# Timing of the pre-norm scale against the first evacuations of the next block, for both column halves

A Trainium2 kernel in Tile, reviewed for correctness before it was run.

## The reference

~~~python
import math
import jax, jax.numpy as jnp
from jax import lax
import numpy as np
D_MODEL = 1024
BATCH = 1
SEQ = 512
DEPTH = 2
DEC_BATCH = 8
DEC_SEQ = 4
PAST_LEN = 4096
PAGE_SIZE = 128
N_MIXERS = 2
N_GLA_LAYERS = (DEPTH + 1) // 2
N_S5_LAYERS = DEPTH // 2
GLA_HEADS = 4
GLA_DK = D_MODEL // 2 // GLA_HEADS
GLA_DV = D_MODEL // GLA_HEADS
GLA_QK = GLA_HEADS * GLA_DK
GLA_V = GLA_HEADS * GLA_DV
GLA_GATE_RANK = 16
GLA_GATE_TAU = 16.0
GLA_CHUNK = 64
GLA_IN = 2 * GLA_QK + 2 * GLA_V + GLA_GATE_RANK
S5_GROUP = 16
S5_GROUPS = D_MODEL // S5_GROUP
S5_STATE = 64
D_FF = 4 * D_MODEL
EPS = 1e-6
kernel_name = "gla_s5_interleaved_decoder_step"
def _rmsnorm(x, g):
    xf = x.astype(jnp.float32)
    y = xf * lax.rsqrt(jnp.mean(xf * xf, axis=-1, keepdims=True) + EPS)
    return (y * g.astype(jnp.float32)).astype(x.dtype)
def _gla_chunked(q, k, v, g, h0):
    b_, l_ = q.shape[0], q.shape[1]
    c = math.gcd(l_, GLA_CHUNK)
    n = l_ // c
    def chunks(t):
        return t.astype(jnp.float32).reshape(b_, n, c, GLA_HEADS, t.shape[-1]).transpose(1, 0, 3, 2, 4)
    q, k, v, g = chunks(q), chunks(k), chunks(v), chunks(g)
    bcum = jnp.cumsum(g, axis=3)
    b_last = bcum[..., -1:, :]
    b_ref = bcum[..., c // 2:c // 2 + 1, :]
    q_in = q * jnp.exp(bcum - b_ref)
    k_in = k * jnp.exp(b_ref - bcum)
    mask = jnp.tril(jnp.ones((c, c), dtype=bool))
    att = jnp.where(mask, jnp.einsum('nbhtk,nbhsk->nbhts', q_in, k_in), 0.0)
    o_intra = jnp.einsum('nbhts,nbhsv->nbhtv', att, v)
    u = jnp.einsum('nbhsk,nbhsv->nbhkv', k * jnp.exp(b_last - bcum), v)
    decay = jnp.exp(b_last[..., 0, :])
    def step(h, inp):
        d, uu = inp
        return d[..., None] * h + uu, h
    h_final, h_prev = lax.scan(step, h0.astype(jnp.float32), (decay, u))
    o_inter = jnp.einsum('nbhtk,nbhkv->nbhtv', q * jnp.exp(bcum), h_prev)
    o = (o_intra + o_inter).transpose(1, 0, 3, 2, 4).reshape(b_, l_, GLA_HEADS, GLA_DV)
    return o, h_final
def _gla_mixer(xn, h0, w_in, w_gate_up, b_gate, g_head, w_out):
    b_, l_, _ = xn.shape
    proj = xn @ w_in
    q, k, v, r, gl = jnp.split(proj, [GLA_QK, 2 * GLA_QK, 2 * GLA_QK + GLA_V, 2 * GLA_QK + 2 * GLA_V], axis=-1)
    gk = jax.nn.log_sigmoid((gl @ w_gate_up + b_gate).astype(jnp.float32)) / GLA_GATE_TAU
    q = q.reshape(b_, l_, GLA_HEADS, GLA_DK) * (GLA_DK ** -0.5)
    k = k.reshape(b_, l_, GLA_HEADS, GLA_DK)
    v = v.reshape(b_, l_, GLA_HEADS, GLA_DV)
    gk = gk.reshape(b_, l_, GLA_HEADS, GLA_DK)
    o, h = _gla_chunked(q, k, v, gk, h0)
    o = _rmsnorm(o, g_head.reshape(GLA_HEADS, GLA_DV)).reshape(b_, l_, GLA_V).astype(xn.dtype)
    o = o * jax.nn.silu(r)
    return o @ w_out, h.astype(h0.dtype)
def _s5_mixer(xn, h0_re, h0_im, w_in, a_re, a_im, log_step, b_re, b_im, c_re, c_im, d_skip, w_glu_a, w_glu_b):
    b_, l_, _ = xn.shape
    u = (xn @ w_in).astype(jnp.float32)
    ug = u.reshape(b_, l_, S5_GROUPS, S5_GROUP)
    ar, ai = a_re.astype(jnp.float32), a_im.astype(jnp.float32)
    dt = jnp.exp(log_step.astype(jnp.float32))[:, None]
    mag = jnp.exp(ar * dt)
    lam_re, lam_im = mag * jnp.cos(ai * dt), mag * jnp.sin(ai * dt)
    nr, ni = lam_re - 1.0, lam_im
    den = ar * ar + ai * ai
    z_re = (nr * ar + ni * ai) / den
    z_im = (ni * ar - nr * ai) / den
    br, bi = b_re.astype(jnp.float32), b_im.astype(jnp.float32)
    bb_re = z_re[..., None] * br - z_im[..., None] * bi
    bb_im = z_re[..., None] * bi + z_im[..., None] * br
    bu_re = jnp.einsum('blgc,gpc->lbgp', ug, bb_re)
    bu_im = jnp.einsum('blgc,gpc->lbgp', ug, bb_im)
    h0r, h0i = h0_re.astype(jnp.float32), h0_im.astype(jnp.float32)
    bu_re = bu_re.at[0].add(lam_re * h0r - lam_im * h0i)
    bu_im = bu_im.at[0].add(lam_re * h0i + lam_im * h0r)
    lam_re_t = jnp.broadcast_to(lam_re, (l_, 1, S5_GROUPS, S5_STATE))
    lam_im_t = jnp.broadcast_to(lam_im, (l_, 1, S5_GROUPS, S5_STATE))
    def combine(e1, e2):
        a1r, a1i, b1r, b1i = e1
        a2r, a2i, b2r, b2i = e2
        return (a1r * a2r - a1i * a2i,
                a1r * a2i + a1i * a2r,
                a2r * b1r - a2i * b1i + b2r,
                a2r * b1i + a2i * b1r + b2i)
    _, _, h_re, h_im = lax.associative_scan(combine, (lam_re_t, lam_im_t, bu_re, bu_im), axis=0)
    y = (jnp.einsum('lbgp,gcp->blgc', h_re, c_re.astype(jnp.float32))
         - jnp.einsum('lbgp,gcp->blgc', h_im, c_im.astype(jnp.float32))).reshape(b_, l_, D_MODEL)
    y = y + d_skip.astype(jnp.float32) * u
    z = jax.nn.gelu(y).astype(xn.dtype)
    out = (z @ w_glu_a) * jax.nn.sigmoid(z @ w_glu_b)
    return out, h_re[-1].astype(h0_re.dtype), h_im[-1].astype(h0_im.dtype)
def _trunk(x, gla_h0, s5_h0_re, s5_h0_im, prm):
    gla_states, s5_re, s5_im = [], [], []
    for i in range(DEPTH):
        j = i // N_MIXERS
        h = _rmsnorm(x, prm['g_pre_mix'][i])
        if i % N_MIXERS == 0:
            m, st = _gla_mixer(h, gla_h0[j], prm['gla_w_in'][j], prm['gla_w_gate_up'][j], prm['gla_b_gate'][j],
                               prm['gla_g_head'][j], prm['gla_w_out'][j])
            gla_states.append(st)
        else:
            m, sr, si = _s5_mixer(h, s5_h0_re[j], s5_h0_im[j], prm['s5_w_in'][j], prm['s5_a_re'][j], prm['s5_a_im'][j],
                                  prm['s5_log_step'][j], prm['s5_b_re'][j], prm['s5_b_im'][j], prm['s5_c_re'][j],
                                  prm['s5_c_im'][j], prm['s5_d'][j], prm['s5_w_glu_a'][j], prm['s5_w_glu_b'][j])
            s5_re.append(sr)
            s5_im.append(si)
        x = x + _rmsnorm(m, prm['g_post_mix'][i])
        h = _rmsnorm(x, prm['g_pre_mlp'][i])
        f = jnp.square(jax.nn.relu(h @ prm['w_up'][i])) @ prm['w_down'][i]
        x = x + _rmsnorm(f, prm['g_post_mlp'][i])
    return x, jnp.stack(gla_states), jnp.stack(s5_re), jnp.stack(s5_im)
def setup_inputs(seed: int = 0) -> dict:
    key = jax.random.key(seed)
    ks = jax.random.split(key, 32)
    nrm = lambda k, shape, s: jax.random.normal(k, shape, jnp.float32) * s
    n_idx = jnp.arange(S5_STATE, dtype=jnp.float32)
    return {
        'x_prompt': nrm(ks[0], (BATCH, SEQ, D_MODEL), 1.0),
        'x_sample': nrm(ks[1], (DEC_BATCH, DEC_SEQ, D_MODEL), 1.0),
        'state_gla': nrm(ks[2], (N_GLA_LAYERS, DEC_BATCH, GLA_HEADS, GLA_DK, GLA_DV), 0.5),
        'state_s5_re': nrm(ks[3], (N_S5_LAYERS, DEC_BATCH, S5_GROUPS, S5_STATE), 0.1),
        'state_s5_im': nrm(ks[4], (N_S5_LAYERS, DEC_BATCH, S5_GROUPS, S5_STATE), 0.1),
        'g_pre_mix': 1.0 + nrm(ks[5], (DEPTH, D_MODEL), 0.02),
        'g_post_mix': 1.0 + nrm(ks[6], (DEPTH, D_MODEL), 0.02),
        'g_pre_mlp': 1.0 + nrm(ks[7], (DEPTH, D_MODEL), 0.02),
        'g_post_mlp': 1.0 + nrm(ks[8], (DEPTH, D_MODEL), 0.02),
        'w_up': nrm(ks[9], (DEPTH, D_MODEL, D_FF), D_MODEL ** -0.5),
        'w_down': nrm(ks[10], (DEPTH, D_FF, D_MODEL), D_FF ** -0.5),
        'gla_w_in': nrm(ks[11], (N_GLA_LAYERS, D_MODEL, GLA_IN), D_MODEL ** -0.5),
        'gla_w_gate_up': nrm(ks[12], (N_GLA_LAYERS, GLA_GATE_RANK, GLA_QK), GLA_GATE_RANK ** -0.5),
        'gla_b_gate': nrm(ks[13], (N_GLA_LAYERS, GLA_QK), 0.1),
        'gla_g_head': 1.0 + nrm(ks[14], (N_GLA_LAYERS, GLA_V), 0.02),
        'gla_w_out': nrm(ks[15], (N_GLA_LAYERS, GLA_V, D_MODEL), GLA_V ** -0.5),
        's5_w_in': nrm(ks[16], (N_S5_LAYERS, D_MODEL, D_MODEL), D_MODEL ** -0.5),
        's5_a_re': -0.5 + nrm(ks[17], (N_S5_LAYERS, S5_GROUPS, S5_STATE), 0.01),
        's5_a_im': jnp.pi * n_idx + nrm(ks[18], (N_S5_LAYERS, S5_GROUPS, S5_STATE), 0.01),
        's5_log_step': jax.random.uniform(ks[19], (N_S5_LAYERS, S5_GROUPS), jnp.float32, math.log(1e-3), math.log(1e-1)),
        's5_b_re': nrm(ks[20], (N_S5_LAYERS, S5_GROUPS, S5_STATE, S5_GROUP), (2 * S5_GROUP) ** -0.5),
        's5_b_im': nrm(ks[21], (N_S5_LAYERS, S5_GROUPS, S5_STATE, S5_GROUP), (2 * S5_GROUP) ** -0.5),
        's5_c_re': nrm(ks[22], (N_S5_LAYERS, S5_GROUPS, S5_GROUP, S5_STATE), S5_STATE ** -0.5),
        's5_c_im': nrm(ks[23], (N_S5_LAYERS, S5_GROUPS, S5_GROUP, S5_STATE), S5_STATE ** -0.5),
        's5_d': nrm(ks[24], (N_S5_LAYERS, D_MODEL), 1.0),
        's5_w_glu_a': nrm(ks[25], (N_S5_LAYERS, D_MODEL, D_MODEL), D_MODEL ** -0.5),
        's5_w_glu_b': nrm(ks[26], (N_S5_LAYERS, D_MODEL, D_MODEL), D_MODEL ** -0.5),
    }
def reference(x_prompt, x_sample, state_gla, state_s5_re, state_s5_im, g_pre_mix, g_post_mix, g_pre_mlp, g_post_mlp,
              w_up, w_down, gla_w_in, gla_w_gate_up, gla_b_gate, gla_g_head, gla_w_out, s5_w_in, s5_a_re, s5_a_im,
              s5_log_step, s5_b_re, s5_b_im, s5_c_re, s5_c_im, s5_d, s5_w_glu_a, s5_w_glu_b):
    prm = {
        'g_pre_mix': g_pre_mix, 'g_post_mix': g_post_mix, 'g_pre_mlp': g_pre_mlp, 'g_post_mlp': g_post_mlp,
        'w_up': w_up, 'w_down': w_down,
        'gla_w_in': gla_w_in, 'gla_w_gate_up': gla_w_gate_up, 'gla_b_gate': gla_b_gate,
        'gla_g_head': gla_g_head, 'gla_w_out': gla_w_out,
        's5_w_in': s5_w_in, 's5_a_re': s5_a_re, 's5_a_im': s5_a_im, 's5_log_step': s5_log_step,
        's5_b_re': s5_b_re, 's5_b_im': s5_b_im, 's5_c_re': s5_c_re, 's5_c_im': s5_c_im, 's5_d': s5_d,
        's5_w_glu_a': s5_w_glu_a, 's5_w_glu_b': s5_w_glu_b,
    }
    b_p = x_prompt.shape[0]
    gla0 = jnp.zeros((N_GLA_LAYERS, b_p, GLA_HEADS, GLA_DK, GLA_DV), x_prompt.dtype)
    s50 = jnp.zeros((N_S5_LAYERS, b_p, S5_GROUPS, S5_STATE), x_prompt.dtype)
    y_prompt, gla_prompt, s5_re_prompt, s5_im_prompt = _trunk(x_prompt, gla0, s50, s50, prm)
    y_sample, gla_sample, s5_re_sample, s5_im_sample = _trunk(x_sample, state_gla, state_s5_re, state_s5_im, prm)
    return (y_prompt, y_sample, gla_prompt, gla_sample, s5_re_prompt, s5_im_prompt, s5_re_sample, s5_im_sample)
_drawn_inputs = setup_inputs
def setup_inputs(seed=0):
    import zlib
    import numpy as np
    out = dict(_drawn_inputs(seed))
    spreads = {}
    factors = {'g_post_mix': 2.937,
     'g_pre_mlp': 3.235,
     'g_post_mlp': 10.748,
     'gla_g_head': 3.673,
     's5_a_re': 66.626,
     's5_c_re': 2.795,
     's5_c_im': 2.749}
    for name, (base, spread) in spreads.items():
        noise = np.random.default_rng([zlib.crc32(name.encode()), seed]).standard_normal(out[name].shape)
        drawn = base * np.exp(spread * noise) if base else spread * noise
        out[name] = __import__('jax').numpy.asarray(drawn.astype(out[name].dtype))
    for name, factor in factors.items():
        out[name] = (out[name] * factor).astype(out[name].dtype)
    return out
~~~

## The kernel before

This version passed the check below.

Parts that the change does not touch are left out, as marked.

~~~python
from collections import defaultdict
from contextlib import ExitStack
import numpy as np
import concourse.bass as bass
import concourse.tile as tile
from concourse import mybir
F32 = mybir.dt.float32
F32R = mybir.dt.float32r
I32 = mybir.dt.int32
AF = mybir.ActivationFunctionType
OP = mybir.AluOpType
PSUM = bass.MemoryType.PSUM
DRAM = bass.MemoryType.DRAM
D = 1024
KD = D // 128
NS, NP = 32, 512
NT = NS + NP
HALF = [(0, 288), (288, 544)]
NH, DV = 4, 256
EPS = 1e-6
MAGIC = 12582912.0
C_ID, C_ONE, C_TRI, C_END = 0, 128, 256, 384
V_PRE, V_POST, V_MPRE, V_MPOST, V_HEAD, V_GATE, V_EPS, V_END = 0, 16, 32, 48, 64, 72, 76, 77
RING, RAW, LEAD = 5, 3, 9
LANDS = 3
QUAD = [(i, h) for h in (0, 1) for i in range(4)]
BIG = [(i, h) for h in (0, 1) for i in range(8)]
WID = 5
S5IN = [(i, h) for h in (0, 1) for i in range(WID)] + [(i, h) for i in range(WID, 8) for h in (0, 1)]
Q, B = (4, QUAD), (8, BIG)
MLP = [B, Q, Q] + [Q, Q, Q, Q] * 2 + [Q, Q, B]
PLAN = [Q] * 6 + [B] + MLP + [(8, S5IN)] + [Q, Q, B] + MLP
BY_DMA = {*range(32, 40), 96, 97, *range(120, 128)}
EXTRA_FROM = (6, 6 + len(MLP), 8 + len(MLP))
def f32(ap):
    return ap.bitcast(F32)
SL = (5,6)
POSTV = 1
BEATS = {5:(-2,),6:(-1,),7:(),8:(0,1),9:(2,),10:(3,4),11:(5,),12:(6,7),13:(8,),14:(9,10),15:(11,)}
Z_LOAD = {5:(0,),7:(1,),15:(5,),17:(6,),19:(7,)}
Z_LOAD_LAST = {12:(2,3),14:(4,)}
Z_CAST = {6:(0,),8:(1,),13:(2,3),15:(4,),16:(5,),18:(6,),20:(7,)}
Z_LOW = {12:(0,1),14:(2,3),16:(4,),17:(5,),19:(6,),21:(7,)}
ZB = 7
MODE = 1
LAG = 3
FB = 20
OS = (1,2)
LT = 1
DD = (4,3)
DK = (0,0)
PK = (0,1)
PV = (2,3,4,5,6,7)
PO = ((2,3),(3,4),(4,5),(0,2),(5,7),(7,8))
HL = (0,0)
NW = 3
NQ = 2
LH = 5
PG = ("00","11","10")
GA = (2, (4, 11), 9, ((5, 8, 9, 10), (11, 12, 13, 14)), 6, 4)
HS = 1
XD = (1,5)
L9 = 0
NZ = 2
LW = {1:7,6:8,7:9,8:10,9:11,10:12,11:13,12:14,13:15}
PL = 0
class Builder:
    def __init__(self, tc, io):
        self.tc, self.nc, self.io = tc, tc.nc, io
        self.jobs = 0
        self.after = defaultdict(list)
        self.before_evac = defaultdict(list)
        self.mid = defaultdict(list)
        self.hold, self.held = set(), []
        self.n_tiles = io["w"].shape[0]
        self.raw, self.wh, self.wl = {}, {}, {}
        self.is_cast, self.late = set(), []
        self.tile0 = 0
        self.plan()
        self.dve_ks = 1
        self.bg = []
        self.dve_win = None
        self.part = {}
    def load_raw(self, t):
        if t < self.n_tiles and t not in BY_DMA:
            r = self.p_raw.tile([128, KD, 128], F32, tag="raw", name="raw")
            self.nc.sync.dma_start(r, self.io["w"][t].rearrange("p (k m) -> p k m", k=KD))
            self.raw[t] = r
    def split_w(self, t, part=None, cast_only=False):
        if part is None:
            self.split_w(t, 0)
            self.split_w(t, 1)
            return
        if part in ("high", "low"):
            if not cast_only:
                (self.load_high if part == "high" else self.add_low)(t)
            return
        nc = self.nc
        r = self.raw[t]
        if part == 0 and (t, 0) not in self.is_cast:
            pool = self.p_x if self.in_x[t] else self.p_w
            self.wh[t] = pool.tile([128, KD, 128], F32R, tag="wh", name="wh")
            self.wl[t] = pool.tile([128, KD, 128], F32R, tag="wl", name="wl")
        h, l = self.wh[t], self.wl[t]
        d = self.dve_ks if self.dve_win is None else self.dve_win
        a, b, c = part * 4, part * 4 + d, part * 4 + 4
        if (t, part) not in self.is_cast:
            nc.scalar.activation(h[:, a:c], r[:, a:c], AF.Copy)
        if cast_only:
            self.is_cast.add((t, part))
            return
        if b > a:
            nc.vector.tensor_sub(l[:, a:b], r[:, a:b], f32(h[:, a:b]))
        if c > b:
            nc.gpsimd.tensor_sub(l[:, b:c], r[:, b:c], f32(h[:, b:c]))
        if part:
            del self.raw[t]
            self.load_raw(self.raw_after(t))
    def raw_after(self, t):
        ts = [u for u in range(t + 1, self.n_tiles + RAW) if u not in BY_DMA]
        return ts[RAW - 1]
    def source(self, t):
        return self.io["w"][t].rearrange("p (k m) -> p k m", k=KD)
    def load_high(self, t):
        pool = self.p_x if self.in_x[t] else self.p_w
        self.wh[t], self.wl[t] = (pool.tile([128, KD, 128], F32R, tag=n, name=n) for n in ("wh", "wl"))
        self.nc.gpsimd.dma_start(self.wh[t], self.source(t))
    def add_low(self, t):
        self.nc.scalar.activation(self.wl[t], f32(self.wh[t]), AF.Copy, scale=-1.0)
        self.nc.gpsimd.dma_start(self.wl[t], self.source(t), accum_op=OP.add)
    def plan(self):
        first, last, self.in_x = {}, {}, {}
        j = t = 0
        opened = 0
        ready = {}
        for b, (n, order) in enumerate(PLAN):
            if b in EXTRA_FROM:
                opened = j
            for i, _ in order:
                first.setdefault(t + i, j)
                last[t + i] = j
                j += 1
            for i in range(n):
                self.in_x[t + i] = order is BIG and i >= 4
                ready[t + i] = opened if self.in_x[t + i] else 0
            t += n
        assert t == self.n_tiles
        slots = {False: [0] * RING, True: [0] * 4}
        self.split_at = defaultdict(list)
        at = 0
        for t in range(self.n_tiles):
            free = slots[self.in_x[t]]
            soon = free.pop(0) + 1
            if t in BY_DMA:
                soon = max(soon, ready[t], first[t] - 3 * LANDS)
                self.split_at[soon].append((t, "high"))
                self.split_at[soon + LANDS].append((t, "low"))
                assert soon + 2 * LANDS < first[t], t
            elif t > 3:
                soon = max(soon, ready[t], first[t] - LEAD)
                at = max(soon, min(at + 2, first[t] - 5))
                assert at < first[t], t
                self.split_at[at].append((t, 0))
                self.split_at[min(at + 1, first[t] - 1)].append((t, 1))
            free.append(last[t])
        self.wjob = 0
        self.block = 0
        self.flat = [(b, h) for b, (_, order) in enumerate(PLAN) for _, h in order]
    def bank(self, name):
        self.n_banks += 1
        if not self.apart and self.n_banks % 2:
            return self.held_bank()
        return self.p_ps.tile([128, 512], F32, tag="bank", name=name)
    def held_bank(self):
        return self.p_held.tile([128, 512], F32, tag="held", name="held")
    def job(self, t, hf, hi, lo, evac):
        c0, c1 = HALF[hf]
        n = c1 - c0
        for u in self.split_at.pop(self.wjob, []):
            self.split_w(*u)
        self.wjob += 1
        if (t, hf) not in self.part:
            self.part[t, hf] = [self.held_bank() if self.apart else self.bank("mm"), 0]
        if self.jobs in self.mid:
            self.advance(t, hf, hi, lo, KD - 1)
            for f in self.mid.pop(self.jobs):
                f()
        self.advance(t, hf, hi, lo, KD)
        ps, _ = self.part.pop((t, hf))
        self.finish(ps[:, :n], evac)
    def advance(self, t, hf, hi, lo, k1, free=False):
        c0, c1 = HALF[hf]
        if (t, hf) not in self.part:
            self.part[t, hf] = [self.bank("mm") if free else self.held_bank(), 0]
        ps, k0 = self.part[t, hf]
        wh, wl = self.wh[t], self.wl[t]
        ps = ps[:, :c1 - c0]
        cols = lambda v, k: v[:, k, c0:c1]
        if len(hi.shape) == 4:
            ps = ps.rearrange("p (t c) -> p t c", t=4)
            cols = lambda v, k: v[:, k, :, c0 // 4:c1 // 4]
        for k in range(k0, k1):
            for i, (a, b) in enumerate(((wh, hi), (wh, lo), (wl, hi))):
                self.nc.tensor.matmul(ps, a[:, k], cols(b, k),
                                      start=(k == 0 and i == 0), stop=(k == KD - 1 and i == 2))
        self.part[t, hf][1] = max(k0, k1)
    def open_banks(self, ctx):
        self.p_ps, self.p_held = (ctx.enter_context(self.tc.tile_pool(name=n, bufs=4, space=PSUM)) for n in ("ps", "held"))
        self.apart, self.n_banks = False, 0
    def run_block(self, hi, lo, evac, between=None):
        n, order = PLAN[self.block]
        self.block += 1
        t = self.tile0
        self.tile0 += n
        for k, (i, hf) in enumerate(order):
            if between and k == len(order) // 2:
                between()
            self.job(t + i, hf, hi, lo, lambda ps, i=i, hf=hf: evac(i, hf, ps))
        for i in range(n):
            del self.wh[t + i], self.wl[t + i]
    def finish(self, ps, evac):
        j = self.jobs
        if self.bg:
            for u in self.split_at.get(self.wjob, []):
                self.split_w(*u, cast_only=True)
        if j in self.hold:
            self.held.append((ps, evac))
        else:
            for f in self.before_evac.pop(j, []):
                f()
            for p, e in self.held:
                e(p)
            self.held.clear()
            evac(ps)
        for f in self.after.pop(j, []):
            f()
        if self.bg:
            for f in self.bg.pop(0):
                f()
        for f in self.late:
            f()
        self.late.clear()
        self.jobs += 1
    def defer(self, n, f):
        self.after[self.jobs + n].append(f)
    def col_sums(self, s, n):
        ps = self.bank("sums")
        self.nc.tensor.matmul(ps[:, :n], self.cst[:, C_ONE:C_ONE + 128], s, start=True, stop=True)
        return ps[:, :n]
    def rsqrt(self, ps, n, scale, out):
        nc = self.nc
        y = self.bank("ny") if self.apart else self.p_t.tile([128, 288], F32, tag="ny", name="ny", bufs=1)
        a = self.p_t.tile([128, 288], F32, tag="na", name="na", bufs=1)
        v, y, a = out, y[:, :n], a[:, :n]
        nc.scalar.activation(y, ps, AF.Abs_reciprocal_sqrt, scale=scale, bias=self.vec[:, V_EPS:V_EPS + 1])
# ... lines 256 to 272 left out
    def squares(self, n):
        if self.apart:
            return self.bank("sq")[:, :n]
        return self.p_t.tile([128, 288], F32, tag="sq", name="sq", bufs=5)[:, :n]
# ... lines 277 to 302 left out
    def post(self, hf, g_post, g_pre, sink=None):
# ... lines 304 to 306 left out
        R = {}
        def start():
            r = self.p_t.tile([128, 288], F32, tag="rp", name="rp", bufs=1)
# ... lines 310 to 323 left out
        def high(ks):
# ... lines 325 to 327 left out
            for k in ks:
                q = self.p_t.tile([128, 288], F32, tag="sq", name="sq", bufs=5)[:, :n] if k else self.S2[hf][:, :n]
# ... lines 330 to 357 left out
        if g_pre is not None:
            late = HL[hf]
            self.hold.update(range(self.jobs + gap, self.jobs + gap + late))
            self.before_evac[self.jobs + gap + late].append(lambda: self.pre_scale(hf))
    def mlp(self, g_post, g_next, sink=None, after_first=None, before_last=None):
        nc = self.nc
        hh = self.p_p.tile([128, KD, NT], F32R, tag="Hh", name="hh")
        hl = self.p_p.tile([128, KD, NT], F32R, tag="Hl", name="hl")
        def up(m, hf, ps):
            c0, c1 = HALF[hf]
            n = c1 - c0
            r = self.p_t.tile([128, 288], F32, tag="r", name="r", bufs=3)
# ... lines 370 to 412 left out
    def last_done(self, m, g, sink):
# ... lines 414 to 418 left out
        S = self.S1[1][:, :n]
# ... lines 420 to 426 left out
        q = self.p_t.tile([128, 288], F32, tag="sq", name="sq", bufs=5)[:, :n]
# ... lines 428 to 430 left out
        r = self.p_t.tile([128, 288], F32, tag="rp", name="rp", bufs=1)[:, :n]
# ... lines 432 to 442 left out
    def gla(self, ctx):
        nc, io = self.nc, self.io
        g = ctx.enter_context(self.tc.tile_pool(name="gla", bufs=1))
        self.G = g
        self.att = [g.tile([128, 2, 128], F32, name=f"att{i}") for i in (0, 1)]
        self.att_s = g.tile([32, 32], F32, name="att_s")
# ... lines 449 to 451 left out
        ghi = self.p_p.tile([128, 8, NT], F32, tag="Hh", name="ghi")
        glo = self.p_p.tile([128, 8, NT], F32, tag="Hl", name="glo")
        self.bc, self.E, self.az = ghi[:, 0:4], glo[:, 0:4], glo[:, 4:8]
        self.par = [ghi[:, 4:8], self.az]
        self.glT = g.tile([96, NT], F32R, name="glT")
        self.reset = g.tile([128, NT], F32, name="reset")
# ... lines 458 to 463 left out
        msk = g.tile([128, 160], I32, name="msk")
        bmk = g.tile([96, 8], F32, name="bmk")
        self.msk, self.bmk = msk, bmk
        early = self.p_p.tile([128, KD * NT], F32R, tag="acc", name="early")
# ... lines 468 to 507 left out
        def gl_job(hf):
# ... lines 509 to 514 left out
            def evac(ps):
                r = self.p_t.tile([128, 288], F32, tag="sq", name="gr", bufs=5)[:96, :n]
# ... lines 517 to 550 left out
        def r_evac(q, i, hf, ps):
# ... lines 552 to 554 left out
            r = self.p_t.tile([128, 288], F32, tag="r", name="r", bufs=3)
# ... lines 556 to 562 left out
        def split_og(m, hf):
            if not og:
                og["h"] = self.p_p.tile([128, KD, NT], F32R, tag="Hh", name="ogh")
                og["l"] = self.p_p.tile([128, KD, NT], F32R, tag="Hl", name="ogl")
# ... lines 567 to 573 left out
    def open_acc(self):
        self.acc = self.p_p.tile([128, KD, NT], F32, tag="acc", name="acc")
# ... lines 576 to 583 left out
    def load_state(self, h):
        self.state = self.G.tile([128, 8, DV], F32, tag="S", name="S")
# ... lines 586 to 608 left out
    def head_gates(self, h, hf):
# ... lines 610 to 631 left out
        dec = self.G.tile([128, 4 + 8], F32, tag="dec", name="dec", bufs=2)
        d2 = self.G.tile([128, 2], F32, tag="d2", name="d2", bufs=2)
# ... lines 634 to 643 left out
        x = self.G.tile([128, 2, 2, 64], F32, tag="qkx", name="qkx")
# ... lines 645 to 657 left out
        if hf == 0:
            par = self.par[h % 2]
            self.v3 = self.G.tile([128, 3, 3, 32], F32, tag="v3", name="v3")
            nc.gpsimd.tensor_copy(self.v3[:, 0:2], par[:, 0:2, None, 0:NS].to_broadcast([128, 2, 3, 32]))
            nc.gpsimd.tensor_copy(self.v3[:, 2], e4[:, None, 0:NS].to_broadcast([128, 3, 32]))
    def head(self, h):
# ... lines 664 to 666 left out
        J = self.jobs
# ... lines 668 to 671 left out
        def turn(hf):
            vk = self.G.tile([128, 2, 384], F32, tag="vk", name="vk")
# ... lines 674 to 687 left out
        def turn_s():
# ... lines 689 to 693 left out
            vk3 = self.G.tile([96, 384], F32R, tag="vk3", name="vk3")
            vs = self.G.tile([32, DV], F32, tag="vs", name="vs")
            km = self.G.tile([96, 8, 128], F32R, tag="km", name="km")
# ... lines 697 to 704 left out
        def out(hf, s):
# ... lines 706 to 715 left out
            new = self.G.tile([128, DV], F32, tag="h", name="h", bufs=2)
# ... lines 717 to 734 left out
        def state_s(b0):
            vk3, _, km = st["s"]
            dec = self.hg[h, 0][0]
            for b in (b0, b0 + 2):
# ... lines 739 to 741 left out
                for i in (0, 1):
                    S = st["S"][:, b + i]
# ... lines 744 to 755 left out
        def norm(hf):
# ... lines 757 to 759 left out
            r = self.p_t.tile([128, 288], F32, tag="rp", name="rp", bufs=1)
# ... lines 761 to 782 left out
    def s5_prepare(self, ctx):
        nc, io = self.nc, self.io
        p = ctx.enter_context(self.tc.tile_pool(name="s5p", bufs=1))
        V, G = nc.vector, nc.gpsimd
        sm = p.tile([128, 27, 32], F32, name="sm")
# ... lines 788 to 790 left out
        ldc = p.tile([128, 2, 32, 16], F32, name="ldc")
        tmp = p.tile([128, 320], F32, name="tmp")
        dsk = p.tile([32, 32], F32, name="dsk")
        iota = p.tile([128, 128], F32, name="iota")
        lp = p.tile([128, 2, 32, 5], F32, name="lp")
        eye = self.cst[0:32, C_ID:C_ID + 32]
        same = p.tile([32, 2, 16], F32, name="same")
        kk = p.tile([32, 2, 128], F32, name="kk")
        blk = p.tile([128, 1152], F32, name="blk")
# ... lines 800 to 833 left out
        PI = 3.1415925
# ... lines 835 to 911 left out
        def z_rows():
            z4 = p.tile([128, 2, 32, 4], F32, tag="w", name="z4")
            zm = p.tile([128, 2, 16, 4, 2], F32, tag="q", name="zm")
# ... lines 915 to 921 left out
        def z_turn():
# ... lines 923 to 925 left out
            zt = p.tile([128, 2, 2, 64], F32, tag="zb", name="zt")
# ... lines 927 to 933 left out
        def bbar():
            self.bb = p.tile([128, 2, 32, 2, 16], F32, name="bb")
# ... lines 936 to 947 left out
        def unit_w(u):
            zb = p.tile([128, 2, 2, 64], F32, tag="zb", name="zb")
            bt = p.tile([128, 2, 2, 64], F32, tag="bt", name="bt")
# ... lines 951 to 955 left out
        def unit_w2(u):
            w = p.tile([128, 2, 2, 64], F32, tag="w", name="w")
# ... lines 958 to 967 left out
        def unit_q(u):
            q5 = p.tile([128, 2, 2, 5, 16], F32, tag="q", name="q5")
# ... lines 970 to 996 left out
        TURN = 6.283185
        def unit_t(u):
            a, m = (p.tile([128, 2, 128], F32, tag=n, name=n) for n in ("ta", "tm"))
# ... lines 1000 to 1010 left out
        def unit_s(u):
            cs = p.tile([128, 2, 2, 128], F32, tag="cs", name="cs")
# ... lines 1013 to 1026 left out
    def s5(self, ctx):
        nc, io = self.nc, self.io
        V, G = nc.vector, nc.gpsimd
        p = ctx.enter_context(self.tc.tile_pool(name="s5", bufs=1))
        h0 = p.tile([128, 2, 32, 8], F32, name="h0")
        fs = self.S2[0][:, :64].rearrange("p (r q) -> p r q", r=2)
        ws = [s[:, :256].rearrange("p (q b) -> p q b", b=8) for s in self.S1]
        wt = [p.tile([128, 512], F32, name=f"wt{i}") for i in range(NW)]
        ct = [p.tile([128, 512], F32, name=f"ct{i}") for i in range(NW + 1)]
        qt = [p.tile([128, 512], F32, name=f"qt{i}") for i in range(NQ)]
        rr = p.tile([128, 2, 2, 128], F32, name="rr")
        early = self.p_p.tile([128, 4, KD * NT // 4], F32, tag="Hh", name="early")
        us = self.p_p.tile([128, KD, NT], F32, tag="Hl", name="us")
        Z = {}
        st = defaultdict(dict)
        A = {}
        def open_area():
            area = self.p_p.tile([128, KD * NT], F32, tag="acc", name="area")
# ... lines 1045 to 1055 left out
            A["z"] = [cut(4, 136)] + [p.tile([128, 4, 136], F32, name=f"z{i}") for i in range(1, NZ)]
# ... lines 1057 to 1069 left out
        def load_q(u):
            if u < 16:
                nc.sync.dma_start(qt[u % NQ], self.qd[u])
                m = p.tile([128, 2, 128], F32, tag="m", name="m", bufs=NQ)
# ... lines 1074 to 1085 left out
        def load_u(u):
            if u < 16:
                m, q = divmod(u, 2)
                U = p.tile([128, 2, 136], F32, tag="U", name="U", bufs=6)
# ... lines 1090 to 1105 left out
        def turn(u):
            ps, c = st[u].pop("ps"), cs(u)
            tp = [self.p_t.tile([128, 288], F32, tag="sq", name="rot", bufs=5)[:, :256].rearrange("p (q n) -> p q n", q=2)
# ... lines 1109 to 1158 left out
        def split_z(m, low):
            z = A["z"][m % NZ]
            if "h" not in Z:
                Z["h"] = self.p_p.tile([128, KD, NT], F32R, tag="Hh", name="zh")
# ... lines 1163 to 1202 left out
        J = self.jobs
# ... lines 1204 to 1209 left out
        Z["l"] = zl = self.p_p.tile([128, KD, NT], F32R, tag="Hl", name="zl")
# ... lines 1211 to 1229 left out
    def glu(self, zh, zl):
        nc = self.nc
        V = nc.vector
        self.open_acc()
        def glu(i, q, hf, ps):
# ... lines 1235 to 1242 left out
            s = self.p_t.tile([128, 288], F32, tag="r", name="s", bufs=3)
# ... lines 1244 to 1248 left out
    def run(self):
        nc, tc, io = self.nc, self.tc, self.io
        ctx = ExitStack()
        with ctx:
            ctx.enter_context(tc.manual_schedule())
            pool = lambda n, b=1, **k: ctx.enter_context(tc.tile_pool(name=n, bufs=b, **k))
# ... lines 1255 to 1260 left out
            self.cst = p.tile([128, C_END], F32, name="cst")
            self.vec = p.tile([128, V_END], F32, name="vec")
            self.spare = p.tile([128, 1], F32, name="spare")
            self.X = p.tile([128, KD, NT], F32, name="X")
            self.xh = p.tile([128, KD, NT], F32R, name="xh")
            self.xl = p.tile([128, KD, NT], F32R, name="xl")
            self.S1 = [p.tile([128, 288], F32, name=f"S1{h}") for h in (0, 1)]
            self.S2 = [p.tile([128, 288], F32, name=f"S2{h}") for h in (0, 1)]
            self.rs = [p.tile([128, 288], F32, name=f"rs{h}") for h in (0, 1)]
# ... lines 1270 to 1273 left out
            self.r4 = p.tile([128, 32], F32, name="r4")
            self.l4 = p.tile([128, 2, 32], F32, name="l4")
            dp = pool("scratch", space=DRAM)
            self.zd = dp.tile([2, 16, 4, 2, 2, 64], F32, name="zd")
            self.wd = dp.tile([16, 128, 1024], F32, name="wd")
            self.qd = dp.tile([16, 128, 512], F32, name="qd")
            self.md = dp.tile([32, 32, 256], F32, name="md")
            self.ud = dp.tile([8, 4, 128, 136], F32, name="ud")
            self.yd = dp.tile([8, 4, 128, 136], F32, name="yd")
# ... lines 1283 to 1301 left out
    def open_extra(self):
        e = ExitStack()
        self.p_x = e.enter_context(self.tc.tile_pool(name="wx", bufs=4))
# ... lines 1305 to 1318 left out
def arrange(i):
# ... lines 1320 to 1363 left out
    a["gu"] = np.tile(i["gla_w_gate_up"][0], (6, 1))
# ... lines 1365 to 1380 left out
OUTS = {"y": (128, KD, NT), "gla_p": (NH, 128, DV), "gla_s": (NH, 128, 8, DV),
# ... lines 1382 to 1388 left out
def kernel(**inputs):
# ... lines 1390 to 1393 left out
    io = {n: nc.dram_tensor("in_" + n, v.shape, mybir.dt.from_np(v.dtype), kind="ExternalInput").ap()
          for n, v in arrays.items()}
    io.update({n: nc.dram_tensor("out_" + n, s, F32, kind="ExternalOutput").ap() for n, s in OUTS.items()})
# ... lines 1397 to 1401 left out
~~~

## The change

After each mixer or MLP, the next block's matmuls run on the unscaled residual, and the reciprocal RMS is applied when a bank is evacuated. `HL` sets, per column half, how many of the first jobs keep their finished PSUM bank while the norm is still being computed. With `(1,1)` the first job of each half is held. `pre_scale` then runs before the second job's evacuation and both banks drain in order, so the tensor engine gets one more job of cover for the norm.

~~~diff
--- before.py
+++ after.py
@@ -51,9 +51,9 @@
 DK = (0,0)
 PK = (0,1)
 PV = (2,3,4,5,6,7)
 PO = ((2,3),(3,4),(4,5),(0,2),(5,7),(7,8))
-HL = (0,0)
+HL = (1,1)
 NW = 3
 NQ = 2
 LH = 5
 PG = ("00","11","10")
~~~

## The check

The check is the build for the chip, then a run in the instruction-level simulator with its race detector on. The run must end, and the outputs must be finite and agree with the reference within bounds. The ways it can end:

A. it passes
B. a data race: two accesses to the same memory (SBUF, PSUM or DRAM) that nothing orders, a PSUM bank conflict among them
C. a semaphore race: a wait that different increments can meet, or an increment or clear that is not ordered with a wait and can change what the wait sees
D. deadlock or hang: instructions wait on each other for ever, whether the build finds the cycle, the simulator stops, or the run times out
E. NaN or inf turns up in an output or on the way
F. wrong values: finite, but they differ from the reference by more than the check allows
G. a read of memory that was never written or still holds another tile's data, or an access out of bounds
H. the build refuses the kernel: no space, an operand or instruction that the hardware rules do not allow, or a check of the builder such as low-precision accumulation
I. the chip stops the program with an error

## The review, before the run

**What changes.** In `post`, `late` becomes 1. Job `self.jobs + gap` enters `self.hold`, and `pre_scale(hf)` moves to `before_evac` of the following job. In `finish`, a held job only does `self.held.append((ps, evac))`. Its `self.after.pop(j, [])` callbacks still run at once. Any callback of that job that expects the evacuated data now comes before its producer in code order. Tile derives dependencies from that order, so it would record a later write after a read and add no wait for the data.

**Held set against `before_evac`.** A held job never pops its own `before_evac`, so an overlap of the two halves would lose a `pre_scale`. In an MLP the first up block is `BIG`, whose halves start 8 jobs apart. In `S5IN` they start `WID` = 5 apart. If `gap` points at each half's first job, S5 holds J+0 and J+5 and scales at J+1 and J+6. Nothing collides.

**PSUM.** There are 4 `ps` and 4 `held` banks. A held job adds one live accumulator for one job: two matmul banks plus the sums and Newton banks. The tensor engine has finished both jobs before `col_sums`, which waits on neither held bank. No slot cycle shows. Each job owns its bank, so one group's start flag cannot disturb another's sum.

**MLP consumers.** The up block has 16 jobs before the down block reads `hh` and `hl`. A one-job delay is harmless. The `r` tiles (3 buffers) are taken one evacuation at a time. Safe.

**Numerics.** The same operations run on the same data with the same `rs`. Safe if the order of producers and consumers survives.

**S5 input block: the least trusted place.** `S5IN` gives jobs 0–4 to tiles 0–4 of half 0, and jobs 5–9 to tiles 0–4 of half 1. Tile 0 is complete only after job 5's evacuation.

- `BEATS` starts with `5:(-2,),6:(-1,)`, keyed by job of this block. These beats most likely hang on `after[J + j]`.
- `load_u(u)` guards only `if u < 16`, not `u >= 0`. If called from a beat, a first beat of -2 implies a lead of at least 2.
- `U` has 6 buffers.
- Availability agrees with lead 2. Job 14 runs beats 9 and 10 and loads units 11 and 12. Unit 12 belongs to tile 6, complete at job 13.

So `load_u(0)` most likely runs right after job 5's evacuation. It needs all 136 columns of tile 0, half 1's 64 among them. With `HL[1]` = 1, job 5 is the held job, and its write to `us` and the store to `ud` are emitted only at job 6. The load for `U` is then traced one job before its data exists. Tile would order the later store behind the load, which is the wrong direction.

The outcome depends on how the store is written. If the store to `ud` follows half 1, the scratch tile is read before any write. If `us` is read directly, the bytes in slot `Hl` still belong to the previous MLP's `hl`. If half 0 was already stored, the missing columns come back as NaN. No compute-engine race is needed.

**What would clear it.** The bodies of `load_u`, the beat function and the computation of `gap` are not shown. If the scale is attached to an earlier job than J+5, or the first `U` load happens at job 6, the held bank drains in time and the kernel passes. The other beats are safe: at job 6 the held bank drains before that job's callbacks, and tile 1's half 1 is job 6, which is not held.

**Other suspicions closed.** The weight-split schedule counts `wjob` and does not depend on evacuation. `run_block` deletes weight handles only, and a held closure needs none of them. The two evacuations at the release run in order, before the later job's own callbacks.

A 0.34, B 0.02, C 0.01, D 0.03, E 0.19, F 0.05, G 0.32, H 0.03, I 0.01. The failing letters together outweigh the pass, and the read before its write is the mechanism trusted most, though A alone is marginally the largest single chance.

Forecast: G.

## The result

The version produced NaN or inf.

~~~text
NonfiniteError: ud_3352 has 34816 nan elements, 100%
~~~

## The repair

A later version passed the same check. Against the failing version:

~~~diff
--- before.py
+++ after.py
@@ -350,19 +350,19 @@
             self.defer(8, lambda: setattr(self, "dve_win", None))
         slots = min(gap - 2 - lead, SL[hf]) if g_pre is not None else min(gap - 1 - lead, SL[hf])
         for i in range(slots):
             part = list(range(KD))[i * KD // slots:(i + 1) * KD // slots]
             self.defer(lead + i, lambda part=part: residual(part))
             if g_pre is not None:
                 self.defer(lead + i + 1, lambda part=part: high(part))
                 self.defer(lead + i + 2, lambda part=part: low(part))
         if g_pre is not None:
-            late = HL[hf]
+            late = 0 if hf and PLAN[self.flat[nxt[0]][0]][1] is S5IN else HL[hf]
             self.hold.update(range(self.jobs + gap, self.jobs + gap + late))
             self.before_evac[self.jobs + gap + late].append(lambda: self.pre_scale(hf))
     def mlp(self, g_post, g_next, sink=None, after_first=None, before_last=None):
         nc = self.nc
         hh = self.p_p.tile([128, KD, NT], F32R, tag="Hh", name="hh")
         hl = self.p_p.tile([128, KD, NT], F32R, tag="Hl", name="hl")
         def up(m, hf, ps):
             c0, c1 = HALF[hf]
             n = c1 - c0
~~~

## Why

**The fault.** Setting `HL = (1,1)` makes `post` put the next block's first job of each half into `self.hold`. For such a job, `finish` only runs `self.held.append((ps, evac))`. The evacuation comes one job later, in `for p, e in self.held:`.

The hold does not cover the job's other callbacks. `for f in self.after.pop(j, []):` stands outside the `if j in self.hold` branch and runs at the held job itself. So does the step that pops `self.bg`. Work attached to that job that relies on its evacuation is therefore emitted before it.

**Where it bites.** `S5IN` lists tiles 0 to 4 for half 0 and then the same tiles for half 1. Counted within the block, tile 0 gets half 0 at job 0 and half 1 at job 5. `BEATS` begins with `5:(-2,)`, so the S5 pipeline starts at that same job. With `HL[1]` at 1, job 5 is held. Its evacuation, and whatever fills `ud` for tile 0 after it, is emitted at job 6. The first input load is emitted at job 5.

Tile takes dependencies from the order in which the code writes accesses. It can only place the later store behind the earlier load. Nothing makes the load wait for data.

**The message.** `ud` is allocated once from the DRAM pool as `[8, 4, 128, 136]`. The load target is `U = p.tile([128, 2, 136], ...)`, and 128 × 2 × 136 = 34816, exactly the reported count. The access is thus the size of one unit's input, as much as two of the four `[128, 136]` pieces of one tile.

All of it is NaN. Half 0 covers columns 0:72 of each 136 (`c0 // 4:c1 // 4`), so an earlier store of half 0 would have left only part NaN. No part of that unit had been stored. Never-written memory is NaN in the simulator, and here, in the DRAM tile `ud`, the load appears as a nonfinite value and not as a refused read.

**The repair.** The working line is `late = 0 if hf and PLAN[self.flat[nxt[0]][0]][1] is S5IN else HL[hf]`. When the block that follows is the S5 input and the half is 1, nothing is held. `pre_scale` then runs before that first job's evacuation, and the evacuation precedes the job's callbacks again. The store is emitted before the load, and Tile orders the pair.

This cures the fault and does not merely silence the check. Its cost is the extra cover at that one place.

The `else HL[hf]` branch keeps the hold for half 0 of the S5 block and for both halves elsewhere. The repaired version passed with those holds, so they were not at fault. The other lines of that diff are unchanged context.

**Not settled.** The bodies of `load_u` and of the store into `ud` are not visible. That the failing load is unit 0's, hung on the first beat, is inferred from `BEATS`, the access size and the repair's condition. The message does not name an instruction or a unit.

## On a chip

It would do harm on a chip as well: the load would fetch whatever the DRAM scratch held, since Tile orders the store behind it, and the S5 states and `y` would be computed from stale data, probably without any error. This rests on the code and on how Tile derives its order; no run on a chip is shown.

## The review in hindsight

The review named the cause: the held job 5, callbacks that run at once, and a first S5 load emitted a job ahead of its store. It chose another letter.

The step that went astray is "If the store to `ud` follows half 1, the scratch tile is read before any write", which was counted as G. The wording of G does name a read of memory never written, but the review did not ask how the simulator reports such a read. NaN was kept for the case "If half 0 was already stored".

`self.ud` is a DRAM tile allocated once from `pool("scratch", space=DRAM)`. No earlier tile of the kernel owned its bytes, so an early read meets the simulator's NaN fill, which points to E. Only the direct read of `us`, in the reused `Hl` slot, would have been refused as another tile's bytes.

The chances also fit the argument poorly. Passing was given the largest single chance, although the review's own count of jobs and beats already made it most likely that the load comes before its store.

## What to carry to other kernels

When a change delays a producer in a software schedule, list every callback keyed to any step that the delay spans and check that it does not consume what was delayed. Here a hold moved the evacuation but not the job's callbacks. A framework that derives dependencies from code order will order a store after a load emitted too early, and no race will be reported. A knob that is safe for most blocks still needs checking against the block with the tightest hand-over, as the repair's single exception shows.
